# A change to a kernel

A Trainium2 kernel in raw Bass. Each change is traced through the code before it is run; then its result is given, and at the end why.

## The inputs

From the reference program:

~~~python
D_MODEL = 1024
BATCH = 1
SEQ = 1024
DEPTH = 1
DEC_BATCH = 1
DEC_SEQ = 64
PAST_LEN = 256
CHUNK = 64
HEAD_DIM = 64
QBLOCK = 128
EPS = 1e-6
A_HEADS = 4
B_HEADS = 4
B_KV_HEADS = 2
B_WINDOW = 128
B_PREV_CHUNKS = B_WINDOW // CHUNK
C_HEADS = 4
C_QK_DIM = HEAD_DIM // 2
D_HEADS = 4
D_PREV_CHUNKS = 8
D_BAND = D_PREV_CHUNKS * CHUNK
D_REL_CLIP = 128
T5_BUCKETS = 32
T5_MAX_DIST = 128
T5_HEADS = B_HEADS + C_HEADS
FFN_HIDDEN = -(-8 * D_MODEL // (3 * 256)) * 256
IN_SPLITS = (A_HEADS * HEAD_DIM, A_HEADS * HEAD_DIM, A_HEADS * HEAD_DIM,
             B_HEADS * HEAD_DIM, B_KV_HEADS * HEAD_DIM, B_KV_HEADS * HEAD_DIM,
             C_HEADS * HEAD_DIM, C_HEADS * HEAD_DIM, C_HEADS * HEAD_DIM,
             D_HEADS * HEAD_DIM, D_HEADS * HEAD_DIM, D_HEADS * HEAD_DIM)
IN_WIDTH = sum(IN_SPLITS)
MIX_WIDTH = (A_HEADS + B_HEADS + C_HEADS + D_HEADS) * HEAD_DIM
kernel_name = 'hybrid_stream_encoder_step'
F32 = jnp.float32
_drawn_inputs = setup_inputs
def setup_inputs(seed: int = 0) -> dict:
    key = jax.random.key(seed)
    ks = jax.random.split(key, 20)
    nrm = jax.random.normal
    lb = min(B_WINDOW, PAST_LEN)
    ld = min(D_BAND, PAST_LEN)
    return {
        'x_prompt': nrm(ks[0], (BATCH, SEQ, D_MODEL), F32),
        'x_sample': nrm(ks[1], (DEC_BATCH, DEC_SEQ, D_MODEL), F32),
        'cache_a_kv': nrm(ks[2], (DEPTH, DEC_BATCH, PAST_LEN, 2, A_HEADS, HEAD_DIM), F32),
        'cache_b_kv': nrm(ks[3], (DEPTH, DEC_BATCH, lb, 2, B_KV_HEADS, HEAD_DIM), F32),
        'cache_c_kv': nrm(ks[4], (DEPTH, DEC_BATCH, PAST_LEN, 2, C_HEADS, HEAD_DIM), F32),
        'cache_d_kv': nrm(ks[5], (DEPTH, DEC_BATCH, ld, 2, D_HEADS, HEAD_DIM), F32),
        'norm_attn_g': 1.0 + 0.02 * nrm(ks[6], (DEPTH, D_MODEL), F32),
        'w_in': nrm(ks[7], (DEPTH, D_MODEL, IN_WIDTH), F32) * D_MODEL ** -0.5,
        'w_out': nrm(ks[8], (DEPTH, MIX_WIDTH, D_MODEL), F32) * MIX_WIDTH ** -0.5,
        'b_sinks': 0.5 * nrm(ks[9], (DEPTH, B_HEADS), F32),
        'c_lambda': 0.1 * nrm(ks[10], (DEPTH, 4, C_QK_DIM), F32),
        'c_subln_g': 1.0 + 0.02 * nrm(ks[11], (DEPTH, HEAD_DIM), F32),
        'd_rel_bias': 0.1 * nrm(ks[12], (DEPTH, 2 * D_REL_CLIP + 1, D_HEADS), F32),
        't5_bias': 0.1 * nrm(ks[13], (T5_BUCKETS, T5_HEADS), F32),
        'norm_ffn_g': 1.0 + 0.02 * nrm(ks[14], (DEPTH, D_MODEL), F32),
        'w_gate': nrm(ks[15], (DEPTH, D_MODEL, FFN_HIDDEN), F32) * D_MODEL ** -0.5,
        'w_up': nrm(ks[16], (DEPTH, D_MODEL, FFN_HIDDEN), F32) * D_MODEL ** -0.5,
        'w_down': nrm(ks[17], (DEPTH, FFN_HIDDEN, D_MODEL), F32) * FFN_HIDDEN ** -0.5,
        'final_norm_g': 1.0 + 0.02 * nrm(ks[18], (D_MODEL,), F32),
    }
def setup_inputs(seed=0):
    import zlib
    import numpy as np
    out = dict(_drawn_inputs(seed))
    spreads = {}
    factors = {'norm_attn_g': 2.732,
     'b_sinks': 64.0,
     'c_lambda': 5.618,
     'c_subln_g': 6.926,
     'd_rel_bias': 8.0,
     'norm_ffn_g': 4.244,
     'final_norm_g': 8.433,
     'cache_a_kv': 2.687}
    for name, (base, spread) in spreads.items():
        noise = np.random.default_rng([zlib.crc32(name.encode()), seed]).standard_normal(out[name].shape)
        drawn = base * np.exp(spread * noise) if base else spread * noise
        out[name] = __import__('jax').numpy.asarray(drawn.astype(out[name].dtype))
    for name, factor in factors.items():
        out[name] = (out[name] * factor).astype(out[name].dtype)
    return out
~~~

## The kernel

This version passes the check below. Parts that the changes do not touch are left out, as marked.

~~~python
from contextlib import ExitStack
import numpy as np
import concourse.bass as bass
from concourse import mybir
F32 = mybir.dt.float32
F32R = mybir.dt.float32r
ALU = mybir.AluOpType
ACT = mybir.ActivationFunctionType
AX = mybir.AxisListType.X
P = 128
D_MODEL = 1024
SEQ = 1024
DEC = 64
PAST = 256
ROWS = SEQ + DEC
NT = 9
ND = D_MODEL // P
IN_WIDTH = 2816
NIN = IN_WIDTH // P
FFN = 2816
NF = FFN // P
CHUNKS = [(0, 384), (384, 384), (768, 320)]
EPS = 1e-6
NEG = -1e30
LAM_INIT = 0.2
STRIP = 384
QT = {"A": 0, "B": 6, "C": 10, "D": 16}
KTILE = {"A": 2, "B": 8, "C": 12, "D": 18}
K_TILES = [2, 3, 8, 12, 13, 18, 19]
V_TILES = [4, 5, 9, 14, 15, 20, 21]
KC = {"A": 0, "B": 2, "C": 3, "D": 5}
ROW_OFF = {"A": 0, "B": 256, "C": 384, "D": 640}
KV_W = 896
O_TILES = [0, 1, 6, 7, 10, 11, 16, 17]
REACH = {"A": 99, "B": 1, "C": 99, "D": 4}
SAMPLE = 8
# ... lines 37 to 40 left out
        self.n, self.mixer, self.i, self.head, self.part = n, mixer, i, head, part
        self.rows = rows_of(i)
        own = PAST // P if i == SAMPLE else i
        self.first = max(0, own - REACH[mixer])
        self.past = own - self.first
        self.last_w = self.rows
        self.width = self.past * P + self.last_w
        self.blocks = self.past + 1
        self.q_col = i * P
        self.q_tile = QT[mixer] + head // 2
# ... lines 51 to 54 left out
        kv = head // 2 if mixer == "B" else head
        self.v_col = ROW_OFF[mixer] + 64 * kv
    def key_width(self, b):
        return P if b < self.past else self.last_w
def plan_jobs():
    jobs, units = [], []
    for mixer in "ABCD":
        for i in range(NT):
            for head in range(4):
                unit = []
# ... lines 65 to 69 left out
def build(nc, x_prompt, x_sample, cache_a, cache_b, cache_c, cache_d, norm_attn_g, w_in, w_out,
          b_sinks, c_lambda, c_subln_g, d_rel_bias, t5_bias, norm_ffn_g, w_gate, w_up, w_down,
          final_norm_g, bias_select, strips_dram,
          y_prompt, y_sample, a_kv_p, b_kv_p, c_kv_p, d_kv_p, a_kv_s, b_kv_s, c_kv_s, d_kv_s):
    jobs, units = plan_jobs()
    NJ, NU = len(jobs), len(units)
# ... lines 76 to 87 stand in the diff
        u = unit_at(r)
        return u if u is not None and units[u][0].head == 3 else None
    T_LAG, PV_LAG, NORM_LAG, OT_LAG = 2, 3, 4, 5
    for r in range(rounds):
# ... lines 92 to 102 stand in the diff
        def sb(name, shape, dt=F32, to=None):
            return (to or ctx).enter_context(nc.sbuf_tensor(name, shape, dt))
        acc = ctx.enter_context(nc.psum_tensor("acc", [P, 8 * 512], F32))
        def bank(b, width=512, rows=P, at=0):
            return acc[0:rows, b * 512 + at:b * 512 + at + width]
# ... lines 108 to 110 left out
        evac_scale = sb("evac_scale", [P, NIN])
# ... lines 112 to 114 left out
        rstd = sb("rstd", [P, 3 * NT])
        sinks = sb("sinks", [P, 4])
        lam = sb("lam", [P, 8])
# ... lines 118 to 124 stand in the diff
        xhi = sb("xhi", [P, ND, ROWS], F32R, x_split)
        xlo = sb("xlo", [P, ND, ROWS], F32R, x_split)
        x_split.close()
        r1 = ExitStack()
        v_rows = sb("v_rows", [P, NT, KV_W], F32, r1)
        v_cache = sb("v_cache", [P, 2, KV_W], F32, r1)
# ... lines 131 to 146 stand in the diff
        gu_stack.close()
# ... lines 148 to 163 stand in the diff
        win_lo = sb("win_lo", [P, 2, ND, P], F32R, p1)
        p1.close()
        p2 = ExitStack()
        k_cache = sb("k_cache", [P, 2, KV_W], F32, p2)
# ... lines 168 to 184 stand in the diff
        dn_lo = sb("dn_lo", [P, 2, D_MODEL], F32R)
# ... lines 186 to 198 stand in the diff
        consts_ready = sem("consts_ready")
        sq_done = sem("sq_done")
# ... lines 201 to 216 left out
        strip_copied = sem("strip_copied")
        strips_out = sem("strips_out")
        hankel_in = sem("hankel_in")
        prep_ready = sem("prep_ready")
        prep_act = sem("prep_act")
        prep_dve = sem("prep_dve")
        flip_ready = sem("flip_ready")
        swap_in = sem("swap_in")
        krow_out = [sem(f"krow_out{s}") for s in range(2)]
        vrow_out = sem("vrow_out")
        cache_moved = sem("cache_moved")
        bias_ready = sem("bias_ready")
        lam_step = sem("lam_step")
        lam_exp = sem("lam_exp")
        scores_ready = sem("scores_ready")
        vec_step = sem("vec_step")
        max_ready = sem("max_ready")
        exp_done = sem("exp_done")
        keep_masked = sem("keep_masked")
        keep_scanned = sem("keep_scanned")
# ... lines 237 to 250 stand in the diff
        wo_split = sem("wo_split")
        x1_loaded = [sem(f"x1_loaded{j}") for j in range(NT)]
# ... lines 253 to 285 left out
        wout_v = w_out.rearrange("l (d p) e -> p (l d) e", p=P)
# ... lines 287 to 295 left out
        width = {"A": 256, "B": 128, "C": 256, "D": 256}
# ... lines 297 to 303 left out
        N_KROW = [sum(kv_target(m, j) is not None for m in "ABCD") for j in range(NT)]
# ... lines 305 to 307 left out
        prep = []
        n_eng = {"act": 0, "dve": 0}
# ... lines 310 to 316 left out
        for b, lo, hi in ((0, 0, 2), (0, 3, 7), (1, 0, 4), (1, 4, 7)):
            add_prep("c", (b, lo, hi), "act")
        for pair in range(6):
            add_prep("f", pair, "dve")
# ... lines 321 to 340 stand in the diff
        def slot_free(eng, n):
            if n >= 4:
                eng.wait_ge(batch_ready, last_batch_of_unit[unit_of[n - 4]] + 1)
        @block.sync
        def _(sp):
# ... lines 346 to 354 left out
            sp.dma_start(sinks[:], bass.AP(b_sinks.tensor, 0, [[0, P], [1, 4]])).then_inc(consts_in, 16)
# ... lines 356 to 394 left out
            for j in range(NT):
                n = rows_of(j)
                sp.wait_ge(prep_act, 2 * (j + 1))
                sp.wait_ge(prep_dve, 2 * (j + 1))
                for m in "ABCD":
                    to = kv_target(m, j)
                    if to is not None:
                        at = ROW_OFF[m]
                        sp.dma_start(to[:, 0], k_rows[0:n, j % 2, at:at + width[m]]).then_inc(krow_out[j % 2], 16)
                        sp.dma_start(to[:, 1], v_rows[0:n, j, at:at + width[m]]).then_inc(vrow_out, 16)
            sp.wait_ge(prep_act, n_eng["act"])
# ... lines 406 to 416 stand in the diff
            def load_ffn(i, s):
                if s < 4:
                    src = (wg_v, wu_v)[s % 2][:, :, bass.ds((i * 2 + s // 2) * P, P)]
                    dst = ffn_raw[:, s].rearrange("p (d n) -> p d n", n=P)
                else:
                    src = wd_v[bass.ds((i * 2 + (s - 4)) * P, P), :]
                    dst = ffn_raw[:, s]
                sp.dma_start(dst, src).then_inc(raw_loaded[s], 16)
# ... lines 425 to 448 left out
        def _(pe):
            def split_product(out, a_hi, a_lo, b_hi, b_lo, first, last):
                pe.matmul(out, a_hi, b_hi, start=first, stop=False)
                pe.matmul(out, a_hi, b_lo, start=False, stop=False)
                return pe.matmul(out, a_lo, b_hi, start=False, stop=last)
# ... lines 454 to 497 left out
            for n, (kind, info, _, _) in enumerate(prep):
# ... lines 499 to 505 left out
                elif kind == "c":
                    b, lo, hi = info
                    pe.wait_ge(cache_in, 16 * 2 * N_CACHE_K)
                    for t, k in enumerate(range(lo, hi)):
                        mm = pe.transpose(bank(n % 4, P, at=t * P), k_cache[:, b, k * P:(k + 1) * P], ident[:])
                else:
                    pe.wait_ge(hankel_in, 48)
                    pe.wait_ge(flip_ready, 2)
                    mm = pe.matmul(bank(n % 4), flip, hankel[:, 2 * info:2 * info + 2], start=True, stop=True)
                mm.then_inc(prep_ready, 1)
            for n in range(len(prep) - 4, len(prep)):
                wait_prep(pe, n)
            pe.wait_ge(strip_copied, 3)
# ... lines 519 to 550 stand in the diff
                                          prob_slot[job.n % 4][0:job.rows, t * P:t * P + w],
                                          ident[0:job.rows, 0:job.rows])
                    mm.then_inc(batch_ready, 1)
            def values(u):
# ... lines 555 to 577 stand in the diff
                                      ident[0:job.rows, 0:job.rows])
                mm.then_inc(batch_ready, 1)
            for r in range(rounds):
                if r < NJ:
                    scores(jobs[r])
                if unit_at(r - T_LAG) is not None:
                    turn_probs(unit_at(r - T_LAG))
                if unit_at(r - PV_LAG) is not None:
                    values(unit_at(r - PV_LAG))
# ... lines 587 to 594 stand in the diff
                for half in range(2):
                    t = 2 * j + half
# ... lines 597 to 605 stand in the diff
            turn2(NT - 1)
            def ffn(i, first, last):
# ... lines 608 to 624 left out
                for j in range(NT):
                    n = rows_of(j)
                    pe.wait_ge(h_ready, i * 6 + (4 + j // 3))
                    for half in range(2):
# ... lines 629 to 633 left out
                        for k in range(2):
                            rows, cols = slice(j * P, j * P + n), slice(512 * half, 512 * half + 512)
                            mm = split_product(bank(4 + m % 4, 512, n), h_hi[:, k, rows], h_lo[:, k, rows],
                                               dn_hi[:, k, cols], dn_lo[:, k, cols], k == 0, k == 1)
                        mm.then_inc(down_ready, 1)
# ... lines 639 to 676 stand in the diff
                n = rows_of(j)
                act.activation(junk[0:n], src[0:n], ACT.Square, accum_out=sumsq[0:n, col:col + 1])\
                    .then_inc(done, 1)
            def high_part(t, src, dst, ready, done):
# ... lines 681 to 684 left out
                act.copy(dst[:, 4 * half:4 * half + 4, j * P:j * P + n],
                         src.rearrange("p (q n) -> p q n", n=P)[:, :, 0:n]).then_inc(done, 1)
# ... lines 687 to 705 left out
            for n, (kind, info, engine, _) in enumerate(prep):
# ... lines 707 to 709 left out
                if kind == "k":
                    j, at, tiles = info
                    if j >= 2 and at == 0:
                        act.wait_ge(krow_out[j % 2], 16 * sum(N_KROW[j % 2:j:2]))
# ... lines 714 to 716 left out
                else:
                    b, lo, hi = info
                    act.copy(kT_cache[:, lo:hi, b * P:(b + 1) * P],
                             bank(n % 4, P * (hi - lo)).rearrange("p (k n) -> p k n", n=P)).then_inc(prep_act, 1)
            def probabilities(job):
                slot_free(act, job.n)
                w, n = job.width, job.rows
                src = acc[0:n, 2 * (job.n % 2) * 512:2 * (job.n % 2) * 512 + w]
# ... lines 725 to 755 stand in the diff
                    if j >= 2:
                        act.wait_ge(xt2_ready, 2 * (j - 1))
                    square(j, x1[:, j], xs2[:, j % 2], NT + j, sq2_done)
# ... lines 759 to 761 left out
            def ffn(i, first, last):
                for q in range(6):
                    at, n = CHUNKS[q % 3]
# ... lines 765 to 767 left out
                    act.activation(silu[:, q % 2, 0:n], bank(2 * (q % 2), n), ACT.Silu).then_inc(silu_done, 1)
# ... lines 769 to 782 left out
        def _(dve):
            steps = [0]
            def step(ins):
                steps[0] += 1
                ins.then_inc(vec_step, 1)
                dve.wait_ge(vec_step, steps[0])
            def scale_rows(j, src, dst, ready, col, done):
                n = rows_of(j)
                dve.wait_ge(ready, j + 1)
                dve.tensor_scalar(dst[0:n], src[0:n], rstd[0:n, col:col + 1], None, ALU.mult).then_inc(done, 1)
            def gain(t, base, gains, dst, ready, hi_ready, lo_ready, done):
# ... lines 794 to 797 left out
                src = bank(base + t % 4).rearrange("p (q n) -> p q n", n=P)[:, :, 0:n]
                g = gains[:, 4 * half:4 * half + 4].rearrange("p (q o) -> p q o", o=1).to_broadcast([P, 4, n])
                dve.tensor_tensor(dst.rearrange("p (q n) -> p q n", n=P)[:, :, 0:n], src, g, ALU.mult)\
                    .then_inc(done, 1)
            def split_raw(raw, hi, lo, hi_sem, hi_count, done):
                dve.tensor_copy(hi, raw).then_inc(hi_sem, 1)
                dve.wait_ge(hi_sem, hi_count)
# ... lines 805 to 812 stand in the diff
                dve.wait_ge(win_loaded[s], (u - s) * 8 + 16)
                if not first:
# ... lines 815 to 824 left out
            with dve.Fori(1, NIN // 2) as i:
                for s in range(2):
                    split_win(i * 2 + s, s, False)
# ... lines 828 to 837 stand in the diff
                a, b = lam_in[:, 64 * k:64 * k + 32], lam_in[:, 64 * k + 32:64 * k + 64]
                step(dve.tensor_tensor(a, a, b, ALU.mult))
                dve.tensor_reduce(lam[:, k:k + 1], a, AX, ALU.add).then_inc(lam_step, 1)
            for n, (kind, info, engine, _) in enumerate(prep):
                if engine != "dve":
                    continue
                dve.wait_ge(prep_ready, n + 1)
                if kind == "v":
                    j, at, tiles = info
                    w = P * len(tiles)
                    dve.tensor_copy(v_rows[0:rows_of(j), j, at * P:at * P + w], bank(n % 4, w, rows_of(j)))\
                        .then_inc(prep_dve, 1)
                else:
# ... lines 851 to 864 stand in the diff
                base = 2 * (job.n % 2) * 512
# ... lines 866 to 882 stand in the diff
                if job.n >= 2:
                    dve.wait_ge(weights_ready, job.n - 1)
                k = prob_slot[job.n % 4][0:n, 0:w]
# ... lines 886 to 888 left out
            def combine(u):
                a, b = units[u]
                n = a.rows
                dve.wait_ge(exp_done, b.n + 1)
# ... lines 893 to 897 left out
                dve.scalar_tensor_tensor(e0, e1, row_inv[0:n, b.n:b.n + 1], e0, ALU.mult, ALU.add)\
                    .then_inc(combined, 1)
            def output(u):
                job = units[u][0]
                n = job.rows
# ... lines 903 to 909 stand in the diff
                    return
                if job.mixer in "BD":
                    step(dve.reciprocal(row_inv[0:n, job.n:job.n + 1], row_sum[0:n, job.n:job.n + 1]))
                dve.wait_ge(pv_done, u + 1)
                inv = row_inv[0:n, job.n:job.n + 1]
                if job.mixer in "BD":
                    dve.tensor_scalar(dst, src, inv, None, ALU.mult).then_inc(out_done, 1)
                    return
                step(dve.tensor_scalar(dst, src, inv, None, ALU.mult))
                if u - first_c >= 1:
                    dve.wait_ge(cvar_pow, u - first_c)
                dve.scalar_tensor_tensor(sq_small(n), dst, 1.0, dst, ALU.mult, ALU.mult,
                                         accum_out=c_var[0:n, 1:2]).then_inc(cvar_sum, 1)
                dve.wait_ge(cvar_pow, u - first_c + 1)
# ... lines 924 to 931 stand in the diff
                    scan(jobs[r - 1])
# ... lines 933 to 939 stand in the diff
                for e in range(ND):
                    dve.wait_ge(o_hi_ready, ND * c + e + 1)
                    dve.tensor_tensor(olo[:, e, at:at + n], hT[:, O_TILES[e], at:at + n],
# ... lines 943 to 949 stand in the diff
                    n = rows_of(j)
                    dve.wait_ge(x1_loaded[j], 16)
                    for half in range(2):
# ... lines 953 to 955 left out
                        dve.tensor_tensor(part, bank(t % 4, 512, n), part, ALU.add).then_inc(x1_added, 1)
# ... lines 957 to 1087 left out
    cols = np.arange(STRIP - 1)
    out[0, t5_buckets(rel), cols] = 1.0
    row = np.clip(-rel, -128, 128) + 128
# ... lines 1091 to 1113 left out
    for i, shape in enumerate(_OUTS):
# ... lines 1115 to 1118 left out
~~~

## The check

Each version is built for the chip and then run in the instruction-level simulator with its race detector on. The run must end, and the outputs must be finite and agree with the reference within bounds. A version can fail by a data race, a semaphore race, a deadlock, NaN or inf, wrong values, a read of memory that it has not written, or a refusal by the build. The simulator fills memory that was never written with NaN and refuses most reads of bytes that still belong to an earlier tile.

## Change 1, to the kernel above

~~~diff
--- before.py
+++ after.py
@@ -76,12 +76,7 @@
     unit_of = {job.n: u for u, unit in enumerate(units) for job in unit}
     ends = {unit[-1].n: u for u, unit in enumerate(units)}
     batches = {}
-    copied = {"dve": 0, "act": 0}
     rounds = NJ + 6
-    def add_batch(key, mixer):
-        engine = "dve" if mixer == "A" else "act"
-        batches[key] = (len(batches), engine, copied[engine])
-        copied[engine] += 1
     def unit_at(r):
         return ends.get(r)
     def block_at(r):
@@ -92,11 +87,14 @@
         u = unit_at(r - T_LAG)
         if u is not None:
             for b in range(-(-units[u][0].blocks // 4)):
-                add_batch(("p", u, b), units[u][0].mixer)
+                batches[("p", u, b)] = len(batches)
         u = block_at(r - OT_LAG)
         if u is not None:
-            add_batch(("o", u), units[u][0].mixer)
-    by_number = {v[0]: v for v in batches.values()}
+            batches[("o", u)] = len(batches)
+    first_job = {m: next(j.n for j in jobs if j.mixer == m) for m in "ABCD"}
+    first_unit = {m: unit_of[first_job[m]] for m in "ABCD"}
+    p_batches = [n for key, n in sorted(batches.items(), key=lambda kv: kv[1]) if key[0] == "p"]
+    p_index = {n: i for i, n in enumerate(p_batches)}
     with ExitStack() as ctx:
         def sem(name):
             return ctx.enter_context(nc.semaphore(name))
@@ -118,7 +116,7 @@
         c_var = sb("c_var", [P, 12])
         lam_in = sb("lam_in", [P, 128])
         subln = sb("subln", [P, 64])
-        neg_max = sb("neg_max", [P, NJ])
+        low_z = sb("low_z", [P, NJ])
         row_sum = sb("row_sum", [P, NJ])
         row_inv = sb("row_inv", [P, NJ])
         x_split = ExitStack()
@@ -131,16 +129,23 @@
         kT_cache = sb("kT_cache", [P, 7, PAST], F32, r1)
         bias = sb("bias", [P, 12, 2 * P], F32, r1)
         kT_swap = sb("kT_swap", [P, ROWS + P], F32, r1)
+        probs_x = sb("probs_x", [P, D_MODEL], F32, r1)
         r1.close()
+        r1r = ExitStack()
+        v_rows_r = sb("v_rows_r", [P, NT, KV_W], F32R, r1r)
+        v_cache_r = sb("v_cache_r", [P, 2, KV_W], F32R, r1r)
+        kT_cache_r = sb("kT_cache_r", [P, 7, PAST], F32R, r1r)
+        sb("over_bias", [P, 12, 2 * P], F32, r1r)
+        kT_swap_r = sb("kT_swap_r", [P, ROWS + P], F32R, r1r)
+        r1r.close()
         ohi = sb("ohi", [P, ND, ROWS], F32R)
         olo = sb("olo", [P, ND, ROWS], F32R)
         r2 = ExitStack()
         hT = sb("hT", [P, NIN, ROWS], F32, r2)
         r2.close()
-        x1 = sb("x1", [P, NT, D_MODEL], F32)
-        wo_stack = ExitStack()
-        wo_hi = sb("wo_hi", [P, ND, D_MODEL], F32R, wo_stack)
-        wo_stack.close()
+        r2r = ExitStack()
+        hT_r = sb("hT_r", [P, NIN, ROWS], F32R, r2r)
+        r2r.close()
         gu_stack = ExitStack()
         gu_hi = sb("gu_hi", [P, 4, ND, P], F32R, gu_stack)
         gu_lo = sb("gu_lo", [P, 4, ND, P], F32R, gu_stack)
@@ -148,16 +153,13 @@
         y_out = sb("y_out", [P, 2, D_MODEL], F32)
         gain_fin = sb("gain_fin", [P, D_MODEL], F32)
         sq_junk = sb("sq_junk", [P, D_MODEL], F32)
-        pad2 = sb("pad2", [P, 4096], F32)
-        norm2 = ExitStack()
-        xs2 = sb("xs2", [P, 2, D_MODEL], F32, norm2)
-        xg2 = sb("xg2", [P, 2, 512], F32, norm2)
-        norm2.close()
+        sb("behind_gain", [P, 4096], F32)
         h_hi = sb("h_hi", [P, 2, ROWS], F32R)
         h_lo = sb("h_lo", [P, 2, ROWS], F32R)
         silu = sb("silu", [P, 2, 384], F32)
         prod = sb("prod", [P, 2, 384], F32)
-        pad3 = sb("pad3", [P, 640], F32)
+        sb("before_x1", [P, 640], F32)
+        x1 = sb("x1", [P, NT, D_MODEL], F32)
         p1 = ExitStack()
         win_raw = sb("win_raw", [P, 2, ND, P], F32, p1)
         win_hi = sb("win_hi", [P, 2, ND, P], F32R, p1)
@@ -168,17 +170,17 @@
         k_rows = sb("k_rows", [P, 2, KV_W], F32, p2)
         select = sb("select", [P, 4, STRIP], F32, p2)
         hankel = sb("hankel", [P, 12, 2 * P], F32, p2)
+        prep_room = sb("prep_room", [P, 1312], F32, p2)
         p2.close()
         p3 = ExitStack()
-        wo_raw = sb("wo_raw", [P, ND, D_MODEL], F32, p3)
+        q_hi = sb("q_hi", [P, 2, ROWS], F32R, p3)
+        k_hi = sb("k_hi", [P, 2, ROWS + PAST], F32R, p3)
+        v_hi = sb("v_hi", [P, NT + 2, 256], F32R, p3)
+        o_rows = sb("o_rows", [P, 2, 256], F32, p3)
+        probs_e = sb("probs_e", [P, 2, D_MODEL], F32, p3)
         p3.close()
-        p3b = ExitStack()
-        wo_lo = sb("wo_lo", [P, ND, D_MODEL], F32R, p3b)
-        p3b.close()
         p4 = ExitStack()
-        sb("behind", [P, 8192], F32, p4)
-        probs_e = sb("probs_e", [P, 2, D_MODEL], F32, p4)
-        o_rows = sb("o_rows", [P, 2, 256], F32, p4)
+        wo_hi = sb("wo_hi", [P, ND, D_MODEL], F32R, p4)
         p4.close()
         ffn_raw = sb("ffn_raw", [P, 6, D_MODEL], F32)
         dn_hi = sb("dn_hi", [P, 2, D_MODEL], F32R)
@@ -186,13 +188,20 @@
         x_in = [hT[:, 19 + s, 0:D_MODEL] for s in range(3)]
         xs1 = [hT[:, 17 + s, 0:D_MODEL] for s in range(2)]
         xg1 = [hT[:, 16, 512 * s:512 * s + 512] for s in range(2)]
-        prep_space = probs_e[:].rearrange("p a b -> p (a b)")
+        prep_space = prep_room[:]
         strips = prep_space[0:4, 0:3 * STRIP].rearrange("h (g n) -> h g n", g=3)
         flip = prep_space[:, 1152:1152 + P]
         table = prep_space[:, 1280:1312].rearrange("p (c h) -> p c h", c=4)
-        prob_slot = [hT[:, 20, 0:D_MODEL], hT[:, 21, 0:D_MODEL], probs_e[:, 0, :], probs_e[:, 1, :]]
+        prob_slot = [hT[:, 9, 0:D_MODEL], probs_x[:], probs_e[:, 0, :], probs_e[:, 1, :]]
         keep_scan = [hT[:, 4, 0:D_MODEL + 1], hT[:, 5, 0:D_MODEL + 1]]
-        probs_t = [hT[:, 14 + s, 0:D_MODEL].rearrange("p (b q) -> p b q", q=P) for s in range(2)]
+        pt_hi = [hT_r[:, 14 + s, 0:D_MODEL].rearrange("p (b q) -> p b q", q=P) for s in range(2)]
+        pt_lo = [hT_r[:, 20 + s, 0:D_MODEL].rearrange("p (b q) -> p b q", q=P) for s in range(2)]
+        WO_TILE = [2, 3, 4, 5, 8, 12, 0, 1]
+        EARLY_WO = 6
+        wo_raw = [hT[:, t, 0:D_MODEL] for t in WO_TILE]
+        wo_lo = [hT_r[:, t, 0:D_MODEL] for t in WO_TILE]
+        xs2 = hT[:, 10:12, 0:D_MODEL]
+        xg2 = hT[:, 9, 0:D_MODEL].rearrange("p (s n) -> p s n", s=2)
         consts_in = sem("consts_in")
         x_loaded = [sem(f"x_loaded{s}") for s in range(3)]
         ident_ready = sem("ident_ready")
@@ -237,14 +246,18 @@
         weights_ready = sem("weights_ready")
         combined = sem("combined")
         batch_ready = sem("batch_ready")
-        copied_dve = sem("copied_dve")
-        copied_act = sem("copied_act")
+        pt_hi_ready = sem("pt_hi_ready")
+        batch_copied = sem("batch_copied")
+        qk_hi_ready = sem("qk_hi_ready")
+        qk_split = sem("qk_split")
+        v_hi_ready = sem("v_hi_ready")
+        v_split = sem("v_split")
         pv_done = sem("pv_done")
         out_done = sem("out_done")
         cvar_sum = sem("cvar_sum")
         cvar_mean = sem("cvar_mean")
         cvar_pow = sem("cvar_pow")
-        wo_loaded = sem("wo_loaded")
+        wo_loaded = [sem(f"wo_loaded{e}") for e in range(ND)]
         o_hi_ready = sem("o_hi_ready")
         o_split = sem("o_split")
         wo_hi_ready = sem("wo_hi_ready")
@@ -321,20 +334,36 @@
         def wait_prep(eng, n):
             _, _, engine, index = prep[n]
             eng.wait_ge(prep_act if engine == "act" else prep_dve, index + 1)
-        def wait_batch(eng, n):
-            _, engine, index = by_number[n]
-            eng.wait_ge(copied_act if engine == "act" else copied_dve, index + 1)
+        def qk_parts(m):
+            t, k, c = QT[m], KTILE[m], KC[m]
+            parts = [(hT[:, t + i], q_hi[:, i], hT_r[:, t + i]) for i in range(2)]
+            if m == "B":
+                parts += [(hT[:, k], k_hi[:, 0, 0:ROWS], hT_r[:, k]),
+                          (kT_swap[:], k_hi[:, 1, 0:ROWS + P], kT_swap_r[:]),
+                          (kT_cache[:, c, P:PAST], k_hi[:, 0, ROWS:ROWS + P], kT_cache_r[:, c, P:PAST])]
+            else:
+                parts += [(hT[:, k + i], k_hi[:, i, 0:ROWS], hT_r[:, k + i]) for i in range(2)]
+                parts += [(kT_cache[:, c:c + 2], k_hi[:, :, ROWS:ROWS + PAST], kT_cache_r[:, c:c + 2])]
+            return parts
+        def v_parts(m):
+            w, at = width[m], ROW_OFF[m]
+            old = slice(1, 2) if m == "B" else slice(0, 2)
+            return [(v_rows[:, 0:NT - 1, at:at + w], v_hi[:, 0:NT - 1, 0:w], v_rows_r[:, 0:NT - 1, at:at + w]),
+                    (v_rows[0:DEC, NT - 1, at:at + w], v_hi[0:DEC, NT - 1, 0:w], v_rows_r[0:DEC, NT - 1, at:at + w]),
+                    (v_cache[:, old, at:at + w], v_hi[:, NT + old.start:NT + 2, 0:w], v_cache_r[:, old, at:at + w])]
+        QK_PARTS, V_PARTS = 5, 3
+        V_ROUND = 2
         def wait_weights(eng, u):
             mixer = units[u][0].mixer
             if mixer == "A":
                 eng.wait_ge(weights_ready, u + 1)
             elif mixer == "C":
-                eng.wait_ge(combined, u + 1 - first_c)
+                eng.wait_ge(combined, u + 1 - first_unit["C"])
             else:
                 eng.wait_ge(exp_done, units[u][-1].n + 1)
-        first_c = next(u for u, unit in enumerate(units) if unit[0].mixer == "C")
+        first_c = first_unit["C"]
         last_batch_of_unit = {}
-        for key, (n, _, _) in batches.items():
+        for key, n in batches.items():
             if key[0] == "p":
                 last_batch_of_unit[key[1]] = max(last_batch_of_unit.get(key[1], 0), n)
         a_jobs = sum(job.mixer == "A" for job in jobs)
@@ -406,11 +435,14 @@
             for a, b in ((0, 64), (64, 0)):
                 sp.dma_start(kT_swap[a:a + 64, ROWS:ROWS + P], kT_cache[b:b + 64, KC["B"], P:2 * P])\
                     .then_inc(swap_in, 16)
-            for s in range(2):
-                sp.wait_ge(krow_out[s], 16 * sum(N_KROW[s::2]))
-            sp.wait_ge(prep_ready, len(prep))
-            for e in range(ND):
-                sp.dma_start(wo_raw[:, e], wout_v[:, e]).then_inc(wo_loaded, 16)
+            sp.wait_ge(exp_done, first_job["D"])
+            sp.wait_ge(batch_ready, last_batch_of_unit[first_unit["D"] - 1] + 1)
+            sp.wait_ge(out_done, first_unit["D"])
+            for e in range(EARLY_WO):
+                sp.dma_start(wo_raw[e], wout_v[:, e]).then_inc(wo_loaded[e], 16)
+            sp.wait_ge(o_split, 3 * ND)
+            for e in range(EARLY_WO, ND):
+                sp.dma_start(wo_raw[e], wout_v[:, e]).then_inc(wo_loaded[e], 16)
             sp.wait_ge(o_split, 3 * ND)
             for j in range(NT):
                 sp.dma_start(x1[0:rows_of(j), j], x_dram(j)).then_inc(x1_loaded[j], 16)
@@ -519,32 +551,39 @@
             def keys(job):
                 p = slice(job.p0, job.p0 + job.dim)
                 m, tile = job.mixer, job.head // 2
-                swapped = m == "B" and job.head // 2 != job.head % 2
                 if m == "B":
-                    tile = 0
-                new = kT_swap[p, 0:ROWS] if swapped else hT[p, KTILE[m] + tile, :]
+                    tile = int(job.head // 2 != job.head % 2)
+                    low = kT_swap_r[p, 0:ROWS] if tile else hT_r[p, KTILE[m], :]
+                    old = kT_swap_r[p, ROWS:ROWS + P] if tile else kT_cache_r[p, KC[m], P:PAST]
+                    old_hi = k_hi[p, tile, ROWS:ROWS + P]
+                else:
+                    low = hT_r[p, KTILE[m] + tile, :]
+                    old, old_hi = kT_cache_r[p, KC[m] + tile, :], k_hi[p, tile, ROWS:ROWS + PAST]
+                high = k_hi[p, tile, 0:ROWS]
                 if job.i != SAMPLE:
                     a, w = job.first * P, job.width
-                    return [(c, new[:, a + c:a + min(c + 512, w)]) for c in range(0, w, 512)]
-                old = kT_swap[p, ROWS - P:ROWS + P] if swapped else kT_cache[p, KC[m] + tile, :]
-                return [(0, old[:, job.first * P:PAST]), (job.past * P, new[:, SEQ:ROWS])]
+                    cuts = [(c, a + c, a + min(c + 512, w)) for c in range(0, w, 512)]
+                    return [(c, high[:, x:y], low[:, x:y]) for c, x, y in cuts]
+                return [(0, old_hi, old), (job.past * P, high[:, SEQ:ROWS], low[:, SEQ:ROWS])]
             def scores(job):
                 if job.n >= 2:
                     pe.wait_ge(exp_done, job.n - 1)
-                if job.mixer == "B":
-                    pe.wait_ge(swap_in, 64)
+                if job.n == first_job[job.mixer]:
+                    pe.wait_ge(qk_split, QK_PARTS * ("ABCD".index(job.mixer) + 1))
                 base = 2 * (job.n % 2) * 512
-                q = hT[job.p0:job.p0 + job.dim, job.q_tile, job.q_col:job.q_col + job.rows]
-                for c, k in keys(job):
-                    mm = pe.matmul(acc[0:job.rows, base + c:base + c + k.shape[1]], q, k, start=True, stop=True)
+                p, cols = slice(job.p0, job.p0 + job.dim), slice(job.q_col, job.q_col + job.rows)
+                high, low = q_hi[p, job.head // 2, cols], hT_r[p, job.q_tile, cols]
+                for c, k, k_low in keys(job):
+                    mm = split_product(acc[0:job.rows, base + c:base + c + k.shape[1]], high, low, k, k_low,
+                                       True, True)
                 mm.then_inc(scores_ready, 1)
             def turn_probs(u):
                 job = units[u][0]
                 wait_weights(pe, u)
                 for b in range(-(-job.blocks // 4)):
-                    n, _, _ = batches[("p", u, b)]
+                    n = batches[("p", u, b)]
                     if n >= 2:
-                        wait_batch(pe, n - 2)
+                        pe.wait_ge(batch_copied, n - 1)
                     for t in range(4 * b, min(4 * b + 4, job.blocks)):
                         w = job.key_width(t)
                         mm = pe.transpose(bank(4 + n % 2, job.rows, w, (t % 4) * P),
@@ -555,23 +594,28 @@
                 job = units[u][0]
                 if u >= 2:
                     pe.wait_ge(out_done, u - 1)
+                if u == first_unit[job.mixer]:
+                    pe.wait_ge(v_split, V_PARTS * ("ABCD".index(job.mixer) + 1))
+                v = slice(job.v_col, job.v_col + 64)
+                v_h = slice(job.v_col - ROW_OFF[job.mixer], job.v_col - ROW_OFF[job.mixer] + 64)
                 for t in range(job.blocks):
                     w = job.key_width(t)
                     if t % 4 == 0:
-                        wait_batch(pe, batches[("p", u, t // 4)][0])
-                    v = slice(job.v_col, job.v_col + 64)
+                        pe.wait_ge(batch_copied, batches[("p", u, t // 4)] + 1)
                     if job.i != SAMPLE:
-                        rows = v_rows[:, job.first + t, v]
+                        high, low = v_hi[:, job.first + t, v_h], v_rows_r[:, job.first + t, v]
+                    elif t < job.past:
+                        high, low = v_hi[:, NT + job.first + t, v_h], v_cache_r[:, job.first + t, v]
                     else:
-                        rows = v_cache[:, job.first + t, v] if t < job.past else v_rows[0:w, NT - 1, v]
-                    mm = pe.matmul(bank(6 + u % 2, 64, job.rows), probs_t[u % 2][0:w, t, 0:job.rows], rows,
-                                   start=t == 0, stop=t == job.blocks - 1)
+                        high, low = v_hi[0:w, NT - 1, v_h], v_rows_r[0:w, NT - 1, v]
+                    mm = split_product(bank(6 + u % 2, 64, job.rows), pt_hi[u % 2][0:w, t, 0:job.rows],
+                                       pt_lo[u % 2][0:w, t, 0:job.rows], high, low, t == 0, t == job.blocks - 1)
                 mm.then_inc(pv_done, 1)
             def turn_out(u):
                 job = units[u][0]
-                n, _, _ = batches[("o", u)]
+                n = batches[("o", u)]
                 pe.wait_ge(out_done, u + 1)
-                wait_batch(pe, n - 2)
+                pe.wait_ge(batch_copied, n - 1)
                 for t in range(2):
                     mm = pe.transpose(bank(4 + n % 2, job.rows, at=t * P),
                                       o_rows[0:job.rows, (u // 4) % 2, t * P:(t + 1) * P],
@@ -587,8 +631,6 @@
                 if block_at(r - OT_LAG) is not None:
                     turn_out(block_at(r - OT_LAG))
             turn2 = turn_x(lambda j: xs2[:, j % 2], xs2_ready, xg2_ready, xt2_ready, 4)
-            pe.wait_ge(copied_act, copied["act"])
-            pe.wait_ge(wo_split, ND)
             for j in range(NT):
                 n = rows_of(j)
                 pe.wait_ge(o_split, ND * (j // 3 + 1))
@@ -597,9 +639,11 @@
                     if t >= 4:
                         pe.wait_ge(x1_added, t - 3)
                     for e in range(ND):
+                        if t == 0:
+                            pe.wait_ge(wo_split, e + 1)
                         rows, cols = slice(j * P, j * P + n), slice(512 * half, 512 * half + 512)
                         mm = split_product(bank(t % 4, 512, n), ohi[:, e, rows], olo[:, e, rows],
-                                           wo_hi[:, e, cols], wo_lo[:, e, cols], e == 0, e == ND - 1)
+                                           wo_hi[:, e, cols], wo_lo[e][:, cols], e == 0, e == ND - 1)
                     mm.then_inc(mix_ready, 1)
                 if j:
                     turn2(j - 1)
@@ -639,38 +683,14 @@
             ffn(0, True, False)
             with pe.Fori(1, NF // 2) as i:
                 ffn(i, False, False)
-        def copy_batches(eng, name, r):
-            copy = nc.scalar.copy if name == "act" else nc.vector.tensor_copy
-            done = copied_act if name == "act" else copied_dve
-            u = unit_at(r - T_LAG)
-            if u is not None:
-                job = units[u][0]
-                for b in range(-(-job.blocks // 4)):
-                    n, engine, _ = batches[("p", u, b)]
-                    if engine != name:
-                        continue
-                    eng.wait_ge(batch_ready, n + 1)
-                    if b == 0 and u >= 2:
-                        eng.wait_ge(pv_done, u - 1)
-                    lo, hi = 4 * b, min(4 * b + 4, job.blocks)
-                    src = bank(4 + n % 2).rearrange("p (t q) -> p t q", q=P)
-                    dst = probs_t[u % 2]
-                    if job.i == SAMPLE:
-                        if job.past:
-                            copy(dst[:, lo:hi - 1, 0:job.rows], src[:, 0:hi - 1 - lo, 0:job.rows])
-                        ins = copy(dst[0:DEC, hi - 1, 0:job.rows], src[0:DEC, hi - 1 - lo, 0:job.rows])
-                    else:
-                        ins = copy(dst[:, lo:hi], src[:, 0:hi - lo])
-                    ins.then_inc(done, 1)
-            u = block_at(r - OT_LAG)
-            if u is not None:
-                n, engine, _ = batches[("o", u)]
-                if engine == name:
-                    job = units[u][0]
-                    eng.wait_ge(batch_ready, n + 1)
-                    src = bank(4 + n % 2, 2 * P).rearrange("p (t q) -> p t q", q=P)[:, :, 0:job.rows]
-                    copy(hT[:, QT[job.mixer]:QT[job.mixer] + 2, job.q_col:job.q_col + job.rows], src)\
-                        .then_inc(done, 1)
+        def batch_parts(u, b):
+            job, n = units[u][0], batches[("p", u, b)]
+            lo, hi = 4 * b, min(4 * b + 4, job.blocks)
+            src = bank(4 + n % 2).rearrange("p (t q) -> p t q", q=P)
+            if job.i != SAMPLE:
+                return [(src[:, 0:hi - lo], (slice(None), slice(lo, hi)))]
+            parts = [(src[:, 0:hi - 1 - lo, 0:DEC], (slice(None), slice(lo, hi - 1), slice(0, DEC)))]
+            return parts + [(src[0:DEC, hi - 1 - lo, 0:DEC], (slice(0, DEC), hi - 1, slice(0, DEC)))]
         @block.scalar
         def _(act):
             def square(j, src, junk, col, done):
@@ -725,31 +745,55 @@
                 dst = prob_slot[job.n % 4][0:n, 0:w]
                 if job.mixer == "A":
                     act.wait_ge(scores_ready, job.n + 1)
-                    act.activation(dst, src, ACT.Sigmoid, scale=-1.0).then_inc(exp_done, 1)
+                    act.activation(dst, src, ACT.Sigmoid).then_inc(exp_done, 1)
                 else:
                     if job.mixer == "B":
                         w += 1
                         src = acc[0:n, 2 * (job.n % 2) * 512:2 * (job.n % 2) * 512 + w]
                         dst = prob_slot[job.n % 4][0:n, 0:w]
                     act.wait_ge(max_ready, job.n + 1 - a_jobs)
-                    act.activation(dst, src, ACT.Exp, bias=neg_max[0:n, job.n:job.n + 1],
+                    act.activation(dst, src, ACT.Exp, scale=-1.0, bias=low_z[0:n, job.n:job.n + 1],
                                    accum_out=row_sum[0:n, job.n:job.n + 1]).then_inc(exp_done, 1)
+            def high_qk(m):
+                for i, (src, high, _) in enumerate(qk_parts(m)):
+                    act.copy(high, src).then_inc(qk_hi_ready, 1)
+            def high_v(m):
+                act.wait_ge(pv_done, first_unit[m])
+                for src, high, _ in v_parts(m):
+                    act.copy(high, src).then_inc(v_hi_ready, 1)
+            act.wait_ge(prep_dve, n_eng["dve"])
+            for slot in range(2):
+                act.wait_ge(krow_out[slot], 16 * sum(N_KROW[slot::2]))
+            act.wait_ge(vrow_out, 16 * sum(N_KROW))
+            act.wait_ge(swap_in, 64)
             for r in range(rounds):
+                for m in "ABCD":
+                    if r == first_job[m]:
+                        act.wait_ge(scores_ready, r)
+                        high_qk(m)
+                    if r == first_job[m] + V_ROUND + 1:
+                        high_v(m)
                 if r < NJ and jobs[r].mixer == "A":
                     probabilities(jobs[r])
                 if 1 <= r <= NJ and jobs[r - 1].mixer != "A":
                     probabilities(jobs[r - 1])
-                copy_batches(act, "act", r)
+                u = unit_at(r - T_LAG)
+                if u is not None:
+                    for b in range(-(-units[u][0].blocks // 4)):
+                        act.wait_ge(batch_ready, batches[("p", u, b)] + 1)
+                        if b == 0 and u >= 2:
+                            act.wait_ge(pv_done, u - 1)
+                        for src, to in batch_parts(u, b):
+                            ins = act.copy(pt_hi[u % 2][to], src)
+                        ins.then_inc(pt_hi_ready, 1)
             act.wait_ge(pv_done, NU)
-            act.wait_ge(copied_act, copied["act"])
-            act.wait_ge(vrow_out, 16 * sum(N_KROW))
+            act.wait_ge(batch_copied, len(batches))
             for c, (at, n) in enumerate(CHUNKS):
                 for e in range(ND):
                     act.copy(ohi[:, e, at:at + n], hT[:, O_TILES[e], at:at + n]).then_inc(o_hi_ready, 1)
-            act.wait_ge(o_split, 3 * ND)
-            act.wait_ge(wo_loaded, 16 * ND)
             for e in range(ND):
-                act.copy(wo_hi[:, e], wo_raw[:, e]).then_inc(wo_hi_ready, 1)
+                act.wait_ge(wo_loaded[e], 16)
+                act.copy(wo_hi[:, e], wo_raw[e]).then_inc(wo_hi_ready, 1)
             for j in range(NT + 1):
                 if j < NT:
                     act.wait_ge(x1_added, 2 * j + 2)
@@ -805,8 +849,8 @@
                 dve.tensor_tensor(lo, raw, hi.bitcast(F32), ALU.subtract).then_inc(done, 1)
             dve.memset(evac_scale[:], 1.0).then_inc(consts_ready, 1)
             dve.wait_ge(consts_ready, 1)
-            for m, s in (("A", 64 ** -0.5), ("B", 64 ** -0.5), ("C", 32 ** -0.5), ("D", 64 ** -0.5)):
-                ins = dve.memset(evac_scale[:, QT[m]:QT[m] + 2], s)
+            for m, s in (("A", 64), ("B", 64), ("C", 32), ("D", 64)):
+                ins = dve.memset(evac_scale[:, QT[m]:QT[m] + 2], -s ** -0.5)
             ins.then_inc(consts_ready, 1)
             dve.wait_ge(consts_in, 80)
             def split_win(u, s, first):
@@ -828,10 +872,10 @@
             for g in range(3):
                 dve.wait_ge(strip_ready, g + 1)
                 if g == 0:
-                    dve.tensor_copy(strips[:, g], bank(4, STRIP, 4)).then_inc(strip_copied, 1)
+                    dve.tensor_scalar(strips[:, g], bank(4, STRIP, 4), -1.0, None, ALU.mult).then_inc(strip_copied, 1)
                 else:
                     step(dve.tensor_copy(c_var[0:4, 0:1], bank(4 + g, 1, 4)))
-                    dve.tensor_scalar(strips[:, g], bank(4 + g, STRIP, 4), c_var[0:4, 0:1], None, ALU.subtract)\
+                    dve.tensor_scalar(strips[:, g], bank(4 + g, STRIP, 4), c_var[0:4, 0:1], -1.0, ALU.subtract, ALU.mult)\
                         .then_inc(strip_copied, 1)
                     dve.wait_ge(strip_copied, g + 1)
             for k in range(2):
@@ -851,14 +895,15 @@
                     dve.tensor_copy(bias[:, 2 * info:2 * info + 2], bank(n % 4).rearrange("p (h n) -> p h n", n=2 * P))\
                         .then_inc(prep_dve, 1)
             dve.wait_ge(prep_dve, n_eng["dve"])
-            dve.memset(bias[0:64, :, P + 64:2 * P], NEG).then_inc(bias_ready, 1)
-            dve.memset(bias[64:P, 0:4, 0:64], NEG).then_inc(bias_ready, 1)
+            dve.memset(bias[0:64, :, P + 64:2 * P], -NEG).then_inc(bias_ready, 1)
+            dve.memset(bias[64:P, 0:4, 0:64], -NEG).then_inc(bias_ready, 1)
             for s in range(2):
                 step(dve.memset(keep_scan[s][:, D_MODEL:D_MODEL + 1], 1.0))
             dve.wait_ge(lam_exp, 1)
             step(dve.tensor_tensor(lam[:, 4:5], lam[:, 3:4], lam[:, 2:3], ALU.subtract))
             step(dve.tensor_scalar(lam[:, 5:6], lam[:, 4:5], LAM_INIT, None, ALU.subtract))
             step(dve.tensor_scalar(subln[:], subln[:], 1.0 - LAM_INIT, None, ALU.mult))
+            step(dve.tensor_scalar(sinks[:], sinks[:], -1.0, None, ALU.mult))
             dve.wait_ge(bias_ready, 2)
             def maximum(job):
                 n, w = job.rows, job.width
@@ -866,17 +911,19 @@
                 dve.wait_ge(scores_ready, job.n + 1)
                 near = min(w, P + job.last_w)
                 head = 4 * "BCD".index(job.mixer) + job.head
+                start = 3e38
+                if job.mixer == "B":
+                    start = sinks[0:n, job.head:job.head + 1]
+                    dve.tensor_copy(acc[0:n, base + w:base + w + 1], start)
+                if job.mixer == "D" and job.past == 4:
+                    step(dve.memset(acc[64:P, base:base + 64], -NEG))
+                if w > near:
+                    start = low_z[0:n, job.n:job.n + 1]
+                    step(dve.tensor_reduce(start, acc[0:n, base:base + w - near], AX, ALU.min))
                 s = acc[0:n, base + w - near:base + w]
                 b0 = P + job.last_w - near
-                ins = dve.tensor_tensor(s, s, bias[0:n, head, b0:b0 + near], ALU.add)
-                if job.mixer == "B":
-                    ins = dve.tensor_copy(acc[0:n, base + w:base + w + 1], sinks[0:n, job.head:job.head + 1])
-                    w += 1
-                if job.mixer == "D" and job.past == 4:
-                    ins = dve.memset(acc[64:P, base:base + 64], NEG)
-                step(ins)
-                dve.tensor_reduce(neg_max[0:n, job.n:job.n + 1], acc[0:n, base:base + w], AX, ALU.max, negate=True)\
-                    .then_inc(max_ready, 1)
+                dve.tensor_tensor_reduce(s, s, bias[0:n, head, b0:b0 + near], 1.0, start, ALU.add, ALU.min,
+                                         low_z[0:n, job.n:job.n + 1]).then_inc(max_ready, 1)
             def scan(job):
                 n, w = job.rows, job.width
                 dve.wait_ge(keep_masked, job.n + 1)
@@ -903,7 +950,7 @@
                 dst = o_rows[0:n, (u // 4) % 2, 64 * job.head:64 * job.head + 64]
                 src = bank(6 + u % 2, 64, n)
                 if job.head == 0 and u >= 8:
-                    dve.wait_ge(batch_ready, batches[("o", u - 5)][0] + 1)
+                    dve.wait_ge(batch_ready, batches[("o", u - 5)] + 1)
                 if job.mixer == "A":
                     dve.wait_ge(pv_done, u + 1)
                     dve.tensor_copy(dst, src).then_inc(out_done, 1)
@@ -924,8 +971,21 @@
                 dve.scalar_tensor_tensor(dst, dst, c_var[0:n, 3:4], subln[0:n], ALU.mult, ALU.mult)\
                     .then_inc(out_done, 1)
             def sq_small(n):
-                return hT[0:n, 4, 0:64]
+                return hT[0:n, 9, D_MODEL:D_MODEL + 64]
+            def low_qk(m):
+                for i, (src, high, low) in enumerate(qk_parts(m)):
+                    dve.wait_ge(qk_hi_ready, QK_PARTS * "ABCD".index(m) + i + 1)
+                    dve.tensor_tensor(low, src, high.bitcast(F32), ALU.subtract).then_inc(qk_split, 1)
+            def low_v(m):
+                for i, (src, high, low) in enumerate(v_parts(m)):
+                    dve.wait_ge(v_hi_ready, V_PARTS * "ABCD".index(m) + i + 1)
+                    dve.tensor_tensor(low, src, high.bitcast(F32), ALU.subtract).then_inc(v_split, 1)
             for r in range(rounds):
+                for m in "ABCD":
+                    if r == first_job[m]:
+                        low_qk(m)
+                    if r == first_job[m] + V_ROUND + 1:
+                        low_v(m)
                 if r < NJ and jobs[r].mixer != "A":
                     maximum(jobs[r])
                 if 1 <= r <= NJ and jobs[r - 1].mixer == "A":
@@ -933,7 +993,20 @@
                 u = unit_at(r - 2)
                 if u is not None and units[u][0].mixer == "C":
                     combine(u)
-                copy_batches(dve, "dve", r)
+                u = unit_at(r - T_LAG)
+                if u is not None:
+                    for b in range(-(-units[u][0].blocks // 4)):
+                        dve.wait_ge(pt_hi_ready, p_index[batches[("p", u, b)]] + 1)
+                        for src, to in batch_parts(u, b):
+                            ins = dve.tensor_tensor(pt_lo[u % 2][to], src, pt_hi[u % 2][to].bitcast(F32), ALU.subtract)
+                        ins.then_inc(batch_copied, 1)
+                u = block_at(r - OT_LAG)
+                if u is not None:
+                    job, n = units[u][0], batches[("o", u)]
+                    dve.wait_ge(batch_ready, n + 1)
+                    src = bank(4 + n % 2, 2 * P).rearrange("p (t q) -> p t q", q=P)[:, :, 0:job.rows]
+                    dve.tensor_copy(hT[:, QT[job.mixer]:QT[job.mixer] + 2, job.q_col:job.q_col + job.rows], src)\
+                        .then_inc(batch_copied, 1)
                 if unit_at(r - NORM_LAG) is not None:
                     output(unit_at(r - NORM_LAG))
             for c, (at, n) in enumerate(CHUNKS):
@@ -943,7 +1016,7 @@
                                       ohi[:, e, at:at + n].bitcast(F32), ALU.subtract).then_inc(o_split, 1)
             for e in range(ND):
                 dve.wait_ge(wo_hi_ready, e + 1)
-                dve.tensor_tensor(wo_lo[:, e], wo_raw[:, e], wo_hi[:, e].bitcast(F32), ALU.subtract)\
+                dve.tensor_tensor(wo_lo[e], wo_raw[e], wo_hi[:, e].bitcast(F32), ALU.subtract)\
                     .then_inc(wo_split, 1)
             for j in range(NT + 1):
                 if j < NT:
~~~

### Trace

1. The hunks in order.
   - Batch numbering becomes a plain integer, and `first_job`, `first_unit` and `p_index` appear.
   - `neg_max` becomes `low_z`.
   - `r1` gains `probs_x`; aliases `r1r` and `r2r` give F32R names to the same bytes. `x1` moves to the end of the hT region.
   - `p2` gains `prep_room`; `p3` holds `q_hi`, `k_hi`, `v_hi`, `o_rows`, `probs_e`; `p4` holds `wo_hi`.
   - The first `prob_slot`, `pt_hi`, `pt_lo`, `wo_raw`, `wo_lo`, `xs2`, `xg2` are placed in hT tiles.
   - Semaphores: `batch_copied`, `pt_hi_ready` and the qk/v pairs are new; `wo_loaded` becomes one per slice.
   - SP loads wo late. PE scores and values become split products. ACT writes high parts, DVE low parts. Scores change sign, and `maximum` becomes a minimum with `tensor_tensor_reduce`.

2. Do the aliases match byte for byte? r1: `v_rows` 32256, `v_cache` 7168, `kT_cache` 7168, `bias` 12288, `kT_swap` 4864, `probs_x` 4096, total 67840. r1r repeats the first five in that order with `over_bias` between. `ohi`+`olo` take 69632, so `probs_x` stays under hT. hT and `hT_r` are both 95744 at one base. The match is exact.

3. Space. Inside hT: gu 32768 (the same as `y_out`, `gain_fin`, `sq_junk`, `behind_gain`), `h_hi` to 41472, `h_lo` to 50176, `silu` to 53248, `prod` to 56320, `before_x1` to 58880, `x1` to 95744. The old sum was also 95744. Behind it: p2 38016, p3 40960, final 40960; the old p4 was 43008. The peak falls by 2048 bytes.

4. p3 over p2. `q_hi` 0–8704 and `k_hi` 8704–19456 cover `k_cache`, `k_rows`, `select`; `v_hi` and `o_rows` cover part of `select` and `hankel`; `probs_e` at 32768 covers `prep_room`. Can a reader still be active? ACT first waits `prep_dve` in full, both `krow_out`, `vrow_out` and `swap_in` 64. The flip matmuls precede `prep_dve` through `prep_ready`, and they waited for `hankel_in`, hence for the strips. ACT itself consumed the cache transposes. Closed.

5. Are the conversions ordered against readers? At r = `first_job[m]`, ACT waits `scores_ready, r`, so every earlier use of `q_hi` and `k_hi` is complete. It increments `qk_hi_ready` five times per mixer; B's list is 2+3 and the others are 2+2+1, so `QK_PARTS = 5` holds. DVE waits for each part, then subtracts in place into `hT_r`, `kT_cache_r` or `kT_swap_r`; PE waits `qk_split` 5, 10, 15, 20. For V, ACT waits `pv_done, first_unit[m]`, three parts follow, and PE waits `v_split`. The wait of 0 for A is harmless.

6. Could that order lock up? At round 36 (first B), DVE needs ACT's `high_qk`, which needs score 35 from PE round 35, and that needs only earlier rounds. For V, `high_v` sits at `first_job + 3`; the previous mixer's last value product is in PE round `first_job + 2`, whose needs are `out_done` and `batch_copied` of earlier rounds. C's first unit ends one job later, so its values come a round after `high_v`. No cycle forms.

7. Batches. PE waits `batch_copied, n - 1`, so batch n-2 has left bank 4+n%2. ACT copies `pt_hi`, increments `pt_hi_ready`; DVE subtracts from the same bank only after that and increments `batch_copied`. Meanwhile ACT may work on n+1, in the other bank. The Trainium skill's PSUM page makes two engines on one bank an error, read against read included; the two readers here are serialised. DVE copies p then o, in PE's numbering order. Before overwriting a slot ACT waits `pv_done, u - 1`, and `pt_lo` follows through `pt_hi_ready`. Sample: `blocks` 3, hi 3, parts [0:2] and block 2 on 64 rows, just what PE wrote.

8. Do the keys and values index the same data? B sample has first 1: `kT_cache_r[p, KC, 128:256]` with `k_hi` columns 1088:1216, or `kT_swap_r` at 1088:1216 with `k_hi[:, 1]`; the old slice gave the same. B's cached V is `v_hi[:, NT+1]`, written by `old = slice(1, 2)`. `v_h` subtracts `ROW_OFF`, matching 0:w. Two sample chunks share a bank, and the second `start=True` clears only bits after the first group is finished, so data survive.

9. Signs. `-s ** -0.5` is -(s**-0.5), so z = -score. A used sigmoid(-score), now sigmoid(z). The others use exp(-z + min z). Strips are negated in all three groups, `sinks` once with a `step`, masks become +1e30. In `maximum`, B has w = near, so the sink is the start value, and column w is filled for the row sum. D with past 4 has w 640, near 256; the memset of 0:64 lies in the reduced 0:384 and is stepped first. The far minimum is stepped before it is the start value. Each far score has zero bias, since strips 1 and 2 subtract their edge. Values agree.

10. Is the new reduce legal? Its inputs are one PSUM tensor and one SBUF tensor; the Trainium skill's PSUM page allows one PSUM tensor input, and pointer scalars do not count. `start` is a [P,1] pointer or 3e38. It shares `low_z` with the accumulator output: read at the start, written at the end. Whether the builder takes a pointer there is not printed.

11. Early wo loads go to tiles 2, 3, 4, 5, 8, 12: A keys, scan tiles, B and C keys. SP waits `exp_done, first_job["D"]`, the C transposes and `out_done`; D uses 16–19 with 9, 14, 15, 20, 21. `sq_small` moved to tile 9 columns 1024:1088, outside the slot. Tiles 0 and 1 load after `o_split, 3 * ND`. Each slice has its own semaphore.

12. `wo_hi` 32768 covers q_hi through `o_rows`, and ACT dropped its `o_split` wait. It still waited `pv_done, NU` and `batch_copied` in full, so those PE reads are over. `olo` over `probs_x` and `bias` is written by DVE after its last batch, which implies the transposes.

13. `x1` at 58880 begins in tile 13, past tile 12's end at 56576, and is loaded after `o_split`. `xs2` in tiles 10–11 overlaps `h_lo` and `silu`; ACT's silu follows PE's gate products, which follow the transposes, and matmuls complete in order on that engine. `gain_fin` and gu lie over `wo_lo`; the load lines are left out, but formerly these lay over `wo_hi`, read by the same matmuls. `wo_lo` is written in place, element for element, as F32R. PE waits `wo_split, e + 1` on its first pass.

14. Nothing found stands as a fault. The riskiest access is the in-place low part over live F32 bytes in hT, closed by `dve.wait_ge(qk_hi_ready, ...)` and `pe.wait_ge(qk_split, ...)`; the residual doubt is the pointer start of the new reduce and omitted uses of renamed objects. The forecast is a pass.

Verdict before the run: it passes the check (chance of passing: 77 in 100).

### Result

The version passed the check.

## Why change 1 passed

A near version failed with a data race:

~~~text
RaceCondition: Single-core race (core 0)
WRITE(far_low) without proper synchronization with prior op READ(far_low) which is DVE instruction #588, but this WRITE is only synchronized with DVE instructions through #587.
Prior Instruction I-8847 : DVE TENSOR_TENSOR_REDUCE_ADD_MIN wait:S[vec_step]>=67 out=[dt.float32@acc_set+128:[[4096, 128], [1, 256]], dt.float32@low_z_set+88:[[180, 128], [1, 1]]] in=[dt.float32@acc_set+128:[[4096, 128], [1, 256]], dt.float32@bias_set+1024:[[3072, 128], [1, 256]], dt.float32@far_low_set:[[2, 128], [1, 1]], 1] isa_opcode=174 verify=True op_name=TENSOR_TENSOR_REDUCE_ADD_MIN rd1_en=True subdim=0 shape=CustomDveShape.TTSS imm2=0.0 row=1 perf_max=0 stateful=False 
[cut]
~~~

From that version to this one:

~~~diff
--- before.py
+++ after.py
@@ -118,5 +118,4 @@
         subln = sb("subln", [P, 64])
         low_z = sb("low_z", [P, NJ])
-        far_low = sb("far_low", [P, 2])
         row_sum = sb("row_sum", [P, NJ])
         row_inv = sb("row_inv", [P, NJ])
@@ -198,10 +197,10 @@
         pt_hi = [hT_r[:, 14 + s, 0:D_MODEL].rearrange("p (b q) -> p b q", q=P) for s in range(2)]
         pt_lo = [hT_r[:, 20 + s, 0:D_MODEL].rearrange("p (b q) -> p b q", q=P) for s in range(2)]
-        WO_TILE = [2, 3, 4, 5, 8, 12, 10, 11]
+        WO_TILE = [2, 3, 4, 5, 8, 12, 0, 1]
         EARLY_WO = 6
         wo_raw = [hT[:, t, 0:D_MODEL] for t in WO_TILE]
         wo_lo = [hT_r[:, t, 0:D_MODEL] for t in WO_TILE]
-        xs2 = hT[:, 0:2, 0:D_MODEL]
-        xg2 = hT[:, 6, 0:D_MODEL].rearrange("p (s n) -> p s n", s=2)
+        xs2 = hT[:, 10:12, 0:D_MODEL]
+        xg2 = hT[:, 9, 0:D_MODEL].rearrange("p (s n) -> p s n", s=2)
         consts_in = sem("consts_in")
         x_loaded = [sem(f"x_loaded{s}") for s in range(3)]
@@ -439,5 +438,5 @@
             sp.wait_ge(exp_done, first_job["D"])
             sp.wait_ge(batch_ready, last_batch_of_unit[first_unit["D"] - 1] + 1)
-            sp.wait_ge(pt_hi_ready, 1)
+            sp.wait_ge(out_done, first_unit["D"])
             for e in range(EARLY_WO):
                 sp.dma_start(wo_raw[e], wout_v[:, e]).then_inc(wo_loaded[e], 16)
@@ -920,5 +919,5 @@
                     step(dve.memset(acc[64:P, base:base + 64], -NEG))
                 if w > near:
-                    start = far_low[0:n, 0:1]
+                    start = low_z[0:n, job.n:job.n + 1]
                     step(dve.tensor_reduce(start, acc[0:n, base:base + w - near], AX, ALU.min))
                 s = acc[0:n, base + w - near:base + w]
@@ -973,5 +972,5 @@
                     .then_inc(out_done, 1)
             def sq_small(n):
-                return hT[0:n, 4, 0:64]
+                return hT[0:n, 9, D_MODEL:D_MODEL + 64]
             def low_qk(m):
                 for i, (src, high, low) in enumerate(qk_parts(m)):
~~~

The place most easily broken is the running minimum in `maximum`. When `w > near`, a `tensor_reduce` writes the far minimum, and `dve.tensor_tensor_reduce` reads it as its start value. `step` orders that write before the read, but the reduce itself increments only `max_ready`, and DVE does not wait for that.

In the near version the minimum went to `start = far_low[0:n, 0:1]`, one column shared by all jobs. The next job's far reduce therefore overwrote it with nothing ordering DVE behind the previous job's read. The message names this pair: a write of `far_low` against the read in DVE instruction #588, a `TENSOR_TENSOR_REDUCE_ADD_MIN` on `far_low_set`, with the write synchronised only through #587. The rule comes from the message: program order on DVE does not count as synchronisation.

Here `start = low_z[0:n, job.n:job.n + 1]` gives each job its own column. No later job writes it, and within the job `step` orders the far write before the reduce, which then replaces the value with its own result. The other hunks move the `wo`, `xs2`, `xg2` and `sq_small` places and change a wait; the message says nothing of them.

On a chip. No chip run of this version is shown, and a pass in the simulator leaves that open.

The trace in hindsight. The forecast was right. Step 10 decided it, with step 9's note that the far minimum is stepped. Step 10 looked at the read and write inside one instruction but did not ask about the next job's write, which the per-job column answers. Its doubt whether the builder takes a pointer start is settled: it does, since the version built and ran.

Step 12's point that ACT dropped its `o_split` wait is sound. So is step 6's "C's first unit ends one job later, so its values come a round after `high_v`": `high_v` runs at `first_job + 3`; the first C unit ends at `first_job + 1`, and `PV_LAG` 3 puts its values at `first_job + 4`. Step 7's "Sample: `blocks` 3, hi 3" is false for B: with `REACH` 1 its sample has `first` 1, so two blocks, and `batch_parts` gives [0:1] and block 1 on 64 rows, which is again what PE wrote. Step 13 rested on left-out lines for the `gain_fin` load.

To carry over. When a DVE scratch value becomes the start operand of a reduce, check what orders the next job's write behind this job's read; a column per job removes that write, while program order on the engine does not satisfy the race detector.
